# A change to a kernel

A Trainium2 kernel in Tile. Each change is traced through the code before it is run; then its result is given, and at the end why.

## The inputs

From the reference program:

~~~python
D_MODEL = 2048
BATCH = 1
SEQ = 1024
DEPTH = 1
N_META = 16
D_ATTN = D_MODEL // 2
D_LRU = D_MODEL // 2
N_HEADS = 8
HEAD_DIM = D_ATTN // (2 * N_HEADS)
V_DIM = 2 * HEAD_DIM
N_LRU_BLOCKS = 8
LRU_BLOCK = D_LRU // N_LRU_BLOCKS
CONV_WIDTH = 4
LRU_C = 8.0
N_BUCKETS = 32
MAX_DISTANCE = 128
Q_BLOCK = 128
NORM_EPS = 1e-6
SUBLN_EPS = 1e-5
D_IN = 4 * D_ATTN + 2 * D_LRU
NEG_INF = -1e30
kernel_name = "hymba_diffattn_rglru_block"
_first_inputs = setup_inputs
_narrow_inputs = setup_inputs
~~~

The reference program's inputs, by name, type and shape:

~~~text
x: float32 [1, 1024, 2048]
meta_tokens: float32 [16, 2048]
rel_bias: float32 [32, 8]
norm_g: float32 [1, 2048]
w_in: float32 [1, 2048, 6144]
conv_w: float32 [1, 4, 1024]
conv_b: float32 [1, 1024]
w_a: float32 [1, 8, 128, 128]
b_a: float32 [1, 1024]
w_x: float32 [1, 8, 128, 128]
b_x: float32 [1, 1024]
lru_lambda: float32 [1, 1024]
lam_q1: float32 [1, 64]
lam_k1: float32 [1, 64]
lam_q2: float32 [1, 64]
lam_k2: float32 [1, 64]
subln_g: float32 [1, 128]
w_out: float32 [1, 2048, 2048]
final_g: float32 [2048]
~~~

## The kernel

This version passes the check below. Lines that stand in the diff are not repeated here, as marked.

~~~python
import math
from contextlib import ExitStack
import numpy as np
import concourse.bass as bass
import concourse.tile as tile
from concourse import mybir
from concourse.masks import make_identity
F32 = mybir.dt.float32
F32R = mybir.dt.float32r
AF = mybir.ActivationFunctionType
ALU = mybir.AluOpType
AX = mybir.AxisListType
PSUM = bass.MemoryType.PSUM
DRAM = bass.MemoryType.DRAM
P = 128
D = 2048
SEQ = 1024
META = 16
KT = D // P
H = 8
HD = 64
HALF = 512
LA = META + HALF
T_ALL = META + SEQ
NB = 32
VEC = 383
NEG = -1e30
EPS = 1e-6
SUB_EPS = 1e-5
LAM_INIT = 0.8 - 0.6 * math.exp(-0.3 * 0)
M_Q, M_K, M_V, M_GA, M_U, M_GR = 0, 8, 16, 24, 32, 40
def score_chunks(t):
    s = 144 + 128 * t
    if s <= 512:
        return [(0, s)]
    if s <= 656:
        return [(0, s - 256), (s - 256, 256)]
    if s - 512 <= 512:
        return [(0, s - 512), (s - 512, 512)]
    h = (s - 512) // 2
    return [(0, h), (h, h), (s - 512, 512)]
def score_regions(t):
    s = 144 + 128 * t
    near = max(0, s - 256)
    out = []
    for ci, (c0, w) in enumerate(score_chunks(t)):
        regs = []
        if c0 < near:
            regs.append((c0, min(c0 + w, near) - c0, False))
        if c0 + w > near:
            a = max(c0, near)
            regs.append((a, c0 + w - a, True))
        out.append((c0, w, regs))
    return out
class Trunk:
    def __init__(self, tc, aps):
        self.tc = tc
        self.nc = tc.nc
        self.__dict__.update(aps)
    def split(self, hi, lo, src):
# ... lines 61 to 70 stand in the diff
            lo = self.wpool.tile([P, 1024], F32R, tag="wlo", name="wlo", bufs=3)
# ... lines 72 to 114 stand in the diff
        base = LA if B else 0
        nv = 9 if B else 5
        kk = pool.tile([P, 2, nk], F32R, tag="kk", name="kk", bufs=2)
# ... lines 118 to 183 stand in the diff
        for t in range(t0, t0 + 4):
            s_len = 144 + 128 * t
            qc = slice((t - t0) * P, (t - t0 + 1) * P)
            regs = score_regions(t)
            nr = sum(len(r) for _, _, r in regs)
            st = pool.tile([P, 16], F32, tag="st", name="st", bufs=4)
            mx = st[:, 0:2 * nr].rearrange("p (j r) -> p j r", j=2)
            nm, l, rc = st[:, 10:12], st[:, 12:14], st[:, 14:16]
            s = [pool.tile([P, smax], F32, tag="s0", name="s0", bufs=5),
                 pool.tile([P, smax], F32, tag="s1", name="s1", bufs=2)]
            for j in range(2):
# ... lines 195 to 201 stand in the diff
                                     start=False, stop=True)
                    for a, n, near in rr:
                        if near:
                            o = 256 - (s_len - a)
                            nc.vector.tensor_tensor_reduce(
                                out=s[j][:, a:a + n], in0=ps[:, a - c0:a - c0 + n], in1=toep[:, o:o + n],
                                scale=1.0, scalar=-3.0e38, op0=ALU.add, op1=ALU.max,
                                accum_out=mx[:, j, k:k + 1])
                        else:
                            nc.vector.tensor_scalar(
                                out=s[j][:, a:a + n], in0=ps[:, a - c0:a - c0 + n],
                                scalar1=self.b31[:, h:h + 1], scalar2=-3.0e38, op0=ALU.add, op1=ALU.max,
                                accum_out=mx[:, j, k:k + 1])
                        k += 1
            nc.vector.tensor_reduce(out=nm, in_=mx, axis=AX.X, op=ALU.max, negate=True)
            for j in range(2):
                nc.scalar.activation(s[j][:, :s_len], s[j][:, :s_len], AF.Exp, bias=nm[:, j:j + 1],
                                     accum_out=l[:, j:j + 1])
            nc.vector.reciprocal(out=rc, in_=l)
            nc.vector.tensor_scalar(out=rc[:, 1:2], in0=rc[:, 1:2], scalar1=self.lam[:, 0:1], scalar2=None,
                                    op0=ALU.mult)
            nc.scalar.activation(s[1][:, :s_len], s[1][:, :s_len], AF.Copy, scale=rc[:, 1:2])
# ... lines 224 to 229 stand in the diff
            nt = 4 - f
            c0, n = (0, META) if i == 0 else (META + (i - 1) * P, P)
            ps = self.ps.tile([P, 512], F32, tag="T", name="T", bufs=2)
            for t in range(f, 4):
                nc.tensor.transpose(ps[:n, (t - f) * P:(t - f + 1) * P], probs[t][:, c0:c0 + n], self.ident)
            w = nt * P
            ph = pool.tile([P, 512], F32R, tag="pth", name="pth", bufs=2)
            pl = pool.tile([P, 512], F32R, tag="ptl", name="ptl", bufs=2)
            self.split(ph[:n, :w], pl[:n, :w], ps[:n, :w])
            o = pv[:, f * P:]
# ... lines 240 to 269 stand in the diff
        return hi, lo
    def lru_part(self, b, half, pool, gw, carry):
        nc = self.nc
        n = HALF if half else LA
        par = self.lru_par[:, 8 * b:8 * b + 8]
        state = {}
        def u_sink(c0, w):
            def f(ps):
                if c0 == 0:
                    state["ue"] = ue = pool.tile([P, 3 + LA], F32, tag="ue", name="ue", bufs=1)
                    if half:
# ... lines 281 to 287 stand in the diff
        def finish():
            ue = state["ue"]
            uc = pool.tile([P, LA], F32, tag="uc", name="uc", bufs=1)[:, :n]
            nc.vector.tensor_scalar(out=uc, in0=ue[:, 3:3 + n], scalar1=par[:, 3:4], scalar2=par[:, 4:5],
                                    op0=ALU.mult, op1=ALU.add)
# ... lines 293 to 300 stand in the diff
            gates = []
# ... lines 302 to 308 stand in the diff
                    nc.tensor.matmul(ps[:, :w], lhsT=wh, rhs=ul[:, c], start=False, stop=False)
                    nc.tensor.matmul(ps[:, :w], lhsT=wl, rhs=uh[:, c], start=False, stop=True)
                    nc.scalar.activation(o[:, c], ps[:, :w], AF.Sigmoid, bias=par[:, 5 + g:6 + g])
                gates.append(o)
            r, gi = gates
            th = pool.tile([P, LA], F32, tag="th", name="th", bufs=1)[:, :n]
            nc.scalar.activation(th, r, AF.Tanh, scale=self.negc[:, b:b + 1])
            nc.scalar.activation(r, r, AF.Exp, scale=self.posc[:, b:b + 1])
            d = pool.tile([P, LA], F32, tag="dd", name="dd", bufs=2)[:, :n]
            nc.vector.tensor_scalar(out=d, in0=th, scalar1=1.0, scalar2=None, op0=ALU.add)
            nc.vector.reciprocal(out=d, in_=d)
            nc.vector.scalar_tensor_tensor(out=th, in0=th, scalar=2.0, in1=d, op0=ALU.mult, op1=ALU.mult)
            nc.scalar.activation(th, th, AF.Sqrt)
            if not half:
                nc.vector.memset(th[:, 0:1], 1.0)
            nc.vector.tensor_tensor(out=gi, in0=gi, in1=uc, op=ALU.mult)
            nc.vector.tensor_tensor(out=gi, in0=gi, in1=th, op=ALU.mult)
            nc.vector.tensor_tensor_scan(out=d, data0=r, data1=gi,
                                         initial=carry[:, 3:4] if half else 0.0,
                                         op0=ALU.mult, op1=ALU.add)
            if not half:
                nc.vector.tensor_copy(out=carry[:, 3:4], in_=d[:, n - 1:n])
# ... lines 331 to 338 stand in the diff
            self.emit_mix(pool, half, H + b, sg)
        return u_sink, g_sink
    def lru(self, b, pool, hTs, halves):
        gw = self.lru_weights(b, pool)
        if 0 in halves:
            self.carry[b] = self.const.tile([P, 4], F32, tag=f"carry{b}", name="carry")
        ujobs, gjobs = [], []
# ... lines 346 to 368 stand in the diff
        lq = pool.tile([P, 4, HD], F32, name="lq")
        nc.gpsimd.dma_start(out=lq, in_=self.lam_vecs.partition_broadcast(P))
        pr = pool.tile([P, HD], F32, name="pr")
        ls = pool.tile([P, 2], F32, name="ls")
        for i in range(2):
            nc.vector.tensor_tensor(out=pr, in0=lq[:, 2 * i, :], in1=lq[:, 2 * i + 1, :], op=ALU.mult)
            nc.vector.tensor_reduce(out=ls[:, i:i + 1], in_=pr, axis=AX.X, op=ALU.add)
        nc.scalar.activation(ls, ls, AF.Exp)
        self.lam = c.tile([P, 1], F32, name="lam")
        nc.vector.tensor_scalar(out=self.lam, in0=ls[:, 0:1], scalar1=ls[:, 1:2], scalar2=LAM_INIT,
                                op0=ALU.subtract, op1=ALU.add)
        self.b31 = c.tile([P, H], F32, name="b31")
        nc.gpsimd.dma_start(out=self.b31, in_=self.rel_bias[NB - 1].partition_broadcast(P))
        rb = pool.tile([NB, H], F32, name="rb")
        nc.gpsimd.dma_start(out=rb, in_=self.rel_bias)
        oh = pool.tile([NB + 1, VEC + 1], F32, name="oh")
        nc.gpsimd.dma_start(out=oh, in_=self.onehot)
        for h in range(H):
# ... lines 387 to 395 stand in the diff
        nc.gpsimd.dma_start(out=self.lru_par, in_=self.lru_params)
        lam = pool.tile([P, 8], F32, name="lmb")
        nc.vector.tensor_copy(out=lam, in_=self.lru_par.rearrange("p (b k) -> p b k", k=8)[:, :, 7])
        ab = pool.tile([P, 8], F32, name="lab")
        z = pool.tile([P, 8], F32, name="lz")
        z2 = pool.tile([P, 8], F32, name="lz2")
        acc = pool.tile([P, 8], F32, name="lacc")
        nc.vector.tensor_scalar(out=ab, in0=lam, scalar1=-1.0, scalar2=None, op0=ALU.mult)
        nc.vector.tensor_tensor(out=ab, in0=ab, in1=lam, op=ALU.min)
        nc.scalar.activation(z, ab, AF.Exp)
        nc.vector.tensor_scalar(out=acc, in0=z, scalar1=2.0, scalar2=None, op0=ALU.add)
        nc.vector.reciprocal(out=acc, in_=acc)
        nc.vector.tensor_tensor(out=z, in0=z, in1=acc, op=ALU.mult)
        nc.vector.tensor_tensor(out=z2, in0=z, in1=z, op=ALU.mult)
        nc.vector.memset(acc, 1.0 / 17.0)
        for k in (15, 13, 11, 9, 7, 5, 3, 1):
            nc.vector.tensor_tensor(out=acc, in0=acc, in1=z2, op=ALU.mult)
            nc.vector.tensor_scalar(out=acc, in0=acc, scalar1=1.0 / k, scalar2=None, op0=ALU.add)
        nc.vector.scalar_tensor_tensor(out=acc, in0=acc, scalar=2.0, in1=z, op0=ALU.mult, op1=ALU.mult)
        nc.vector.tensor_scalar(out=lam, in0=lam, scalar1=-1.0, scalar2=0.0, op0=ALU.mult, op1=ALU.max)
        nc.vector.tensor_tensor(out=acc, in0=acc, in1=lam, op=ALU.add)
        self.negc = c.tile([P, 8], F32, name="negc")
        self.posc = c.tile([P, 8], F32, name="posc")
        nc.vector.tensor_scalar(out=self.negc, in0=acc, scalar1=8.0, scalar2=None, op0=ALU.mult)
        nc.vector.tensor_scalar(out=self.posc, in0=acc, scalar1=-8.0, scalar2=None, op0=ALU.mult)
    def out_half(self, half, mix, ypool, g_b):
        nc = self.nc
        ys = []
        for t in range(4):
            y = ypool.tile([P, D], F32, tag="y", name="y", bufs=4)
            r = half * HALF + t * P
            nc.sync.dma_start(out=y, in_=self.x[r:r + P, :])
            ss = ypool.tile([P, 8], F32, tag="ss", name="ss", bufs=4)
            ys.append((y, ss))
# ... lines 430 to 436 stand in the diff
                    for t in range(4):
                        tk = slice(t * P, (t + 1) * P)
                        mh, ml = mix[e][:, 0, tk], mix[e][:, 1, tk]
                        nc.tensor.matmul(acc[t], lhsT=mh, rhs=wh, start=(e == 0), stop=False)
                        nc.tensor.matmul(acc[t], lhsT=mh, rhs=wl, start=False, stop=False)
                        nc.tensor.matmul(acc[t], lhsT=ml, rhs=wh, start=False, stop=(e == 15))
            for t in range(4):
                y, ss = ys[t]
                c = slice(cg * 512, (cg + 1) * 512)
                nc.vector.tensor_tensor(out=y[:, c], in0=acc[t], in1=y[:, c], op=ALU.add)
                j = ypool.tile([P, 512], F32, tag="junk", name="junk", bufs=1)
                nc.scalar.activation(j, y[:, c], AF.Square, accum_out=ss[:, cg:cg + 1])
# ... lines 449 to 460 stand in the diff
        tc, nc = self.tc, self.nc
        top = ExitStack()
        self.carry = {}
        self.const = top.enter_context(tc.tile_pool(name="const", bufs=1, side="left"))
        dram = top.enter_context(tc.tile_pool(name="dscr", bufs=1, space=DRAM))
        self.skew = [dram.tile([P, VEC + 1], F32, name=f"skew{h}") for h in range(H)]
        self.kk_d = [dram.tile([P, 2, LA], F32, name=f"kk_d{h}") for h in range(H)]
        self.kl_d = [dram.tile([P, LA], F32, name=f"kl_d{h}") for h in range(H)]
# ... lines 469 to 522 stand in the diff
                self.head(h, 1, hTB, at)
        right.close()
        ps_cm.__exit__(None, None, None)
        fin = ExitStack()
        self.ps = fin.enter_context(tc.tile_pool(name="pso", bufs=1, space=PSUM, reuse_waits="tile"))
        m1 = fin.enter_context(tc.tile_pool(name="m1", bufs=1, side="right", reuse_waits="tile"))
        yp = fin.enter_context(tc.tile_pool(name="yp", bufs=1, side="left", reuse_waits="tile"))
        m2 = fin.enter_context(tc.tile_pool(name="m2", bufs=1, side="left", reuse_waits="tile"))
        mixes = []
        for half in range(2):
            mix = []
            for e in range(16):
                if half == 1 and e < 12:
                    t = m2.tile([P, 2, HALF], F32R, name=f"mixB{e}")
                else:
                    t = m1.tile([P, 2, HALF], F32R, tag="mix", name="mix", bufs=16)
                nc.sync.dma_start(out=t.bitcast(F32), in_=self.mix_d[half][e])
                mix.append(t)
            mixes.append(mix)
            if half == 0:
                g_b = yp.tile([P, D], F32, name="fg_b")
                nc.sync.dma_start(out=g_b, in_=self.final_g.partition_broadcast(P))
            self.out_half(half, mix, yp, g_b)
        fin.close()
        top.close()
def _onehot():
    d = 255 - np.arange(VEC)
    n = np.maximum(d, 1).astype(np.float32) / np.float32(NB // 2)
    big = NB // 2 + (np.log(n) / np.float32(math.log(P / (NB // 2))) * np.float32(NB // 2)).astype(np.int32)
    bucket = np.where(np.maximum(d, 0) < NB // 2, np.maximum(d, 0), np.minimum(big, NB - 1))
    t = np.zeros((NB + 1, VEC + 1), np.float32)
    ok = d >= 0
    t[bucket[ok], np.arange(VEC)[ok]] = 1.0
    t[NB, :VEC][~ok] = NEG
    return t
def kernel(**inputs):
    import concourse.bacc as bacc
    from concourse.bass_utils import run_bass_kernel_spmd
# ... lines 561 to 572 stand in the diff
        "lru_params": par.reshape(8, 8, P).transpose(2, 1, 0).reshape(P, 64),
        "lam_vecs": np.stack([a["lam_q1"][0], a["lam_k1"][0], a["lam_q2"][0], a["lam_k2"][0]]),
        "subln_g": a["subln_g"][0].reshape(P, 1),
        "final_g": a["final_g"],
        "onehot": _onehot(),
    }
    arrays = {k: np.ascontiguousarray(v) for k, v in arrays.items()}
    nc = bacc.Bacc("TRN2", target_bir_lowering=False, num_devices=1)
# ... lines 581 to 587 stand in the diff
~~~

## The check

Each version is built for the chip and then run in the instruction-level simulator with its race detector on. The run must end, and the outputs must be finite and agree with the reference within bounds. A version can fail by a data race, a semaphore race, a deadlock, NaN or inf, wrong values, a read of memory that it has not written, or a refusal by the build. The simulator fills memory that was never written with NaN and refuses most reads of bytes that still belong to an earlier tile. Tile gives a tile its slot at its first write; tiles of one tag take their slots in the order in which the code first writes them, while other ready work may be reordered; a deadlock over slots is found when the kernel is built.

## Change 1, to the kernel above

~~~diff
--- before.py
+++ after.py
@@ -61,10 +61,20 @@
         nc = self.nc
         nc.scalar.activation(hi, src, AF.Copy)
         nc.vector.tensor_tensor(out=lo, in0=src, in1=hi.bitcast(F32), op=ALU.subtract)
-    def load_w(self, src, n=2):
+    def rsqrt(self, out, r, v, t):
+        nc = self.nc
+        nc.scalar.activation(r, v, AF.Sqrt)
+        nc.vector.reciprocal(out=r, in_=r)
+        nc.vector.tensor_tensor(out=t, in0=r, in1=r, op=ALU.mult)
+        nc.vector.tensor_tensor(out=t, in0=t, in1=v, op=ALU.mult)
+        nc.vector.tensor_scalar(out=t, in0=t, scalar1=-0.5, scalar2=1.5, op0=ALU.mult, op1=ALU.add)
+        nc.vector.tensor_tensor(out=out, in0=r, in1=t, op=ALU.mult)
+    def load_in(self, m, a, b):
+        return self.load_w(lambda i: self.w_in[m, :, i * 1024:(i + 1) * 1024], a, b)
+    def load_w(self, src, a, b):
         nc = self.nc
         out = []
-        for i in range(n):
+        for i in range(a, b):
             raw = self.wpool.tile([P, 1024], F32, tag="wraw", name="wraw", bufs=2)
             nc.sync.dma_start(out=raw, in_=src(i))
             hi = self.wpool.tile([P, 1024], F32R, tag="whi", name="whi", bufs=3)
@@ -72,43 +82,63 @@
             self.split(hi, lo, raw)
             out.append((hi, lo))
         return out
-    def proj(self, m, jobs):
-        nc = self.nc
-        ws = self.load_w(lambda i: self.w_in[m, :, i * 1024:(i + 1) * 1024])
-        for hT, c0, n, sink in jobs:
-            ps = self.ps.tile([P, 512], F32, tag="proj", name="proj", bufs=2)
+    def proj(self, *groups):
+        nc = self.nc
+        work = []
+        for m, jobs in groups:
+            ws = self.load_in(m, 0, 2) if isinstance(m, int) else m
+            if len(groups) == 1:
+                work += [[(ws, j)] for j in jobs]
+            else:
+                work.append([(ws, j) for j in jobs])
+        if len(groups) > 1:
+            work = [sum(work, [])]
+        for unit in work:
+            acc = [self.ps.tile([P, 512], F32, tag=j[3], name="proj", bufs=3 if j[3] == "S" else 2) for _, j in unit]
             for kt in range(KT):
-                hi, lo = ws[kt // 8]
                 c = slice((kt % 8) * P, (kt % 8) * P + P)
-                xh = hT[0][kt // 4][:, kt % 4, c0:c0 + n]
-                xl = hT[1][kt // 4][:, kt % 4, c0:c0 + n]
-                nc.tensor.matmul(ps[:, :n], lhsT=hi[:, c], rhs=xh, start=(kt == 0), stop=False)
-                nc.tensor.matmul(ps[:, :n], lhsT=hi[:, c], rhs=xl, start=False, stop=False)
-                nc.tensor.matmul(ps[:, :n], lhsT=lo[:, c], rhs=xh, start=False, stop=(kt == KT - 1))
-            sink(ps)
-    def prep(self, pool, src, n, g_b, dst, done=None):
-        nc = self.nc
-        x = pool.tile([P, D], F32, tag="px", name="px", bufs=1 if done else 3)
-        nc.sync.dma_start(out=x[:n], in_=src)
-        st = pool.tile([P, 8], F32, tag="pst", name="pst", bufs=2)
-        for i in range(4):
-            junk = self.ps.tile([P, 512], F32, tag="S", name="S", bufs=2)
-            nc.scalar.activation(junk[:n], x[:n, i * 512:(i + 1) * 512], AF.Square, accum_out=st[:n, i:i + 1])
-        nc.vector.tensor_reduce(out=st[:n, 4:5], in_=st[:n, 0:4], axis=AX.X, op=ALU.add)
-        nc.scalar.activation(st[:n, 5:6], st[:n, 4:5], AF.Sqrt, bias=self.eps[:n], scale=1.0 / D)
-        nc.vector.reciprocal(out=st[:n, 6:7], in_=st[:n, 5:6])
-        nc.vector.scalar_tensor_tensor(out=x[:n], in0=x[:n], scalar=st[:n, 6:7], in1=g_b[:n],
-                                       op0=ALU.mult, op1=ALU.mult)
-        for g in range(4):
-            ps = self.ps.tile([P, 4, P], F32, tag="T", name="T", bufs=2)
-            for i in range(4):
-                k = 4 * g + i
-                nc.tensor.transpose(ps[:, i, :n], x[:n, k * P:(k + 1) * P], self.ident[:n, :n])
-            hi, lo = dst(g)
-            self.split(hi, lo, ps[:, :, :n])
-            if done:
-                done(g, hi, lo)
-    def head(self, h, half, hT, pool):
+                for (ws, (hT, c0, n, _, _)), ps in zip(unit, acc):
+                    hi, lo = ws[kt // 8]
+                    xh, xl = hT[0][kt][:, c0:c0 + n], hT[1][kt][:, c0:c0 + n]
+                    nc.tensor.matmul(ps[:, :n], lhsT=hi[:, c], rhs=xh, start=(kt == 0), stop=False)
+                    nc.tensor.matmul(ps[:, :n], lhsT=hi[:, c], rhs=xl, start=False, stop=False)
+                    nc.tensor.matmul(ps[:, :n], lhsT=lo[:, c], rhs=xh, start=False, stop=(kt == KT - 1))
+            for (_, j), ps in zip(unit, acc):
+                j[4](ps)
+    def prep(self, pool, src, n, hT, off, bufs):
+        nc = self.nc
+        acc = self.rstd[:, off:off + n]
+        def step(i):
+            raw = pool.tile([P, 2 * n], F32, tag="xraw", name="xraw", bufs=bufs)
+            nc.sync.dma_start(out=raw, in_=src[i])
+            for k in range(2):
+                kt = 2 * i + k
+                x = raw[:, k * n:(k + 1) * n]
+                g = self.g_col[:, kt:kt + 1]
+                if k:
+                    nc.vector.tensor_scalar(out=hT[0][kt], in0=x, scalar1=g, scalar2=None, op0=ALU.mult)
+                else:
+                    nc.scalar.activation(hT[0][kt], x, AF.Copy, scale=g)
+                nc.vector.scalar_tensor_tensor(out=hT[1][kt], in0=x, scalar=g, in1=hT[0][kt].bitcast(F32),
+                                               op0=ALU.mult, op1=ALU.subtract)
+                if kt == 0:
+                    nc.scalar.activation(acc, x, AF.Square)
+                else:
+                    sq = pool.tile([P, n], F32, tag="sqx", name="sqx", bufs=self.sq_bufs)
+                    nc.scalar.activation(sq[:, :n], x, AF.Square)
+                    nc.gpsimd.tensor_tensor(out=acc, in0=acc, in1=sq[:, :n], op=ALU.add)
+        def finish():
+            h = n // 2
+            for c0 in (0, h):
+                ps = self.ps.tile([P, 512], F32, tag="S", name="S", bufs=3)
+                nc.tensor.matmul(ps[:, :h], lhsT=self.ones.bitcast(F32), rhs=acc[:, c0:c0 + h], start=True, stop=True)
+                vr = pool.tile([P, n], F32, tag="sqx", name="vr", bufs=self.sq_bufs)
+                tt = pool.tile([P, n], F32, tag="sqx", name="tt", bufs=self.sq_bufs)
+                v, r, t = vr[:, :h], vr[:, h:2 * h], tt[:, :h]
+                nc.vector.tensor_scalar(out=v, in0=ps[:, :h], scalar1=EPS, scalar2=None, op0=ALU.add)
+                self.rsqrt(self.rstd[:, off + c0:off + c0 + h], r, v, t)
+        return step, finish
+    def head(self, h, half, hT, pool, first=None):
         nc = self.nc
         B = half == 1
         nk = T_ALL if B else LA
@@ -118,66 +148,58 @@
         kl = pool.tile([P, nk], F32R, tag="kl", name="kl", bufs=2)
         vv = pool.tile([P, 2, nv, P], F32R, tag="vv", name="vv", bufs=2)
         vh, vl = vv[:, 0], vv[:, 1]
-        toep = pool.tile([P, 256], F32, tag="toep", name="toep", bufs=2)
-        nc.sync.dma_start(out=toep, in_=bass.AP(
-            tensor=self.skew[h].tensor, offset=self.skew[h].offset + 127, ap=[[VEC, P], [1, 256]]))
         if B:
-            nc.sync.dma_start(out=kk[:, :, :LA].bitcast(F32), in_=self.kk_d[h])
-            nc.sync.dma_start(out=kl[:, :LA].bitcast(F32), in_=self.kl_d[h])
-            nc.sync.dma_start(out=vv[:, :, 1:5, :].bitcast(F32), in_=self.v_d[h])
-            nc.sync.dma_start(out=vv[:META, :, 0, :].bitcast(F32), in_=self.vm_d[h])
+            nc.gpsimd.dma_start(out=kk[:, :, :LA].bitcast(F32), in_=self.kk_d[h])
+            nc.gpsimd.dma_start(out=kl[:, :LA].bitcast(F32), in_=self.kl_d[h])
+            nc.gpsimd.dma_start(out=vv[:, :, 1:5, :].bitcast(F32), in_=self.v_d[h])
+            nc.gpsimd.dma_start(out=vv[:META, :, 0, :].bitcast(F32), in_=self.vm_d[h])
         qq = pool.tile([P, 2, HALF], F32R, tag="qq", name="qq", bufs=2)
-        ql = pool.tile([P, HALF], F32R, tag="ql", name="ql", bufs=1)
         q0 = 0 if B else META
+        rs_q = self.rstd[:, META + half * HALF:META + (half + 1) * HALF]
         def q_sink(ps):
+            if first:
+                first[2]()
+            f = pool.tile([P, HALF], F32, tag="qf", name="qf", bufs=2)
+            nc.vector.scalar_tensor_tensor(out=f, in0=ps, scalar=0.125, in1=rs_q, op0=ALU.mult, op1=ALU.mult)
             for j in range(2):
                 r = slice(64 * j, 64 * j + 64)
-                nc.scalar.activation(qq[r, j, :], ps[r, :], AF.Copy, scale=0.125)
-                nc.vector.scalar_tensor_tensor(out=ql[r, :], in0=ps[r, :], scalar=0.125,
-                                               in1=qq[r, j, :].bitcast(F32), op0=ALU.mult, op1=ALU.subtract)
-            nc.gpsimd.dma_start(out=qq[64:128, 0, :], in_=ql[0:64, :])
-            nc.gpsimd.dma_start(out=qq[0:64, 1, :], in_=ql[64:128, :])
+                self.split(qq[r, j, :], f[r, :], f[r, :])
+            nc.gpsimd.dma_start(out=qq[64:128, 0, :], in_=f[0:64, :])
+            nc.gpsimd.dma_start(out=qq[0:64, 1, :], in_=f[64:128, :])
         def k_sink(c0, n):
             def f(ps):
                 c = slice(base + c0, base + c0 + n)
+                kf = pool.tile([P, HALF], F32, tag="qf", name="qf", bufs=2)
+                nc.vector.tensor_tensor(out=kf[:, :n], in0=ps[:, :n], in1=self.rstd[:, c], op=ALU.mult)
                 for j in range(2):
                     r = slice(64 * j, 64 * j + 64)
-                    nc.scalar.activation(kk[r, j, c], ps[r, :n], AF.Copy)
-                    nc.vector.tensor_tensor(out=kl[r, c], in0=ps[r, :n], in1=kk[r, j, c].bitcast(F32),
-                                            op=ALU.subtract)
+                    self.split(kk[r, j, c], kl[r, c], kf[r, :n])
                 nc.gpsimd.dma_start(out=kk[64:128, 0, c], in_=kk[0:64, 0, c])
                 nc.gpsimd.dma_start(out=kk[0:64, 1, c], in_=kk[64:128, 1, c])
             return f
-        vT = pool.tile([P, nk - base], F32, tag="vT", name="vT", bufs=1)
+        vT = pool.tile([P, nk - base], F32, tag="tmp", name="vT", bufs=2)
         def v_sink(c0, n):
             def f(ps):
-                nc.scalar.activation(vT[:, c0:c0 + n], ps[:, :n], AF.Copy)
+                nc.vector.tensor_tensor(out=vT[:, c0:c0 + n], in0=ps[:, :n],
+                                        in1=self.rstd[:, base + c0:base + c0 + n], op=ALU.mult)
             return f
         eg = pool.tile([P, HALF], F32, tag="eg", name="eg", bufs=2)
         gr = pool.tile([P, HALF], F32, tag="gr", name="gr", bufs=2)
         def g_sink(ps):
-            nc.scalar.activation(eg, ps, AF.Exp, scale=-1.0)
-            nc.vector.tensor_copy(out=gr, in_=ps)
+            nc.vector.tensor_tensor(out=gr, in0=ps, in1=rs_q, op=ALU.mult)
+            nc.scalar.activation(eg, gr, AF.Exp, scale=-1.0)
         kc = [(0, 512)] if B else [(0, 272), (272, 256)]
-        self.proj(M_Q + h, [(hT, q0, HALF, q_sink)])
-        self.proj(M_K + h, [(hT, c0, n, k_sink(c0, n)) for c0, n in kc])
-        self.proj(M_V + h, [(hT, c0, n, v_sink(c0, n)) for c0, n in kc])
-        if not B:
-            ps = self.ps.tile([P, 4, P], F32, tag="T", name="T", bufs=2)
-            nc.tensor.transpose(ps[:META, 0, :], vT[:, 0:META], self.ident)
-            self.split(vh[:META, 0, :], vl[:META, 0, :], ps[:META, 0, :])
-        ps = self.ps.tile([P, 4, P], F32, tag="T", name="T", bufs=2)
-        o = 0 if B else META
-        for i in range(4):
-            nc.tensor.transpose(ps[:, i, :], vT[:, o + i * P:o + (i + 1) * P], self.ident)
-        a = 5 if B else 1
-        self.split(vh[:, a:a + 4, :], vl[:, a:a + 4, :], ps)
-        if not B:
-            nc.gpsimd.dma_start(out=self.kk_d[h], in_=kk.bitcast(F32))
-            nc.gpsimd.dma_start(out=self.kl_d[h], in_=kl.bitcast(F32))
-            nc.gpsimd.dma_start(out=self.v_d[h], in_=vv[:, :, 1:5, :].bitcast(F32))
-            nc.gpsimd.dma_start(out=self.vm_d[h], in_=vv[:META, :, 0, :].bitcast(F32))
-        self.proj(M_GA + h, [(hT, q0, HALF, g_sink)])
+        gq = (M_Q + h, [(hT, q0, HALF, "S" if first else "proj", q_sink)])
+        gk = (M_K + h, [(hT, c0, n, "proj", k_sink(c0, n)) for c0, n in kc])
+        if first:
+            self.proj((first[0], gq[1]), (first[1], gk[1]))
+            first[3]()
+        else:
+            self.proj(gq)
+            self.proj(gk)
+        toep = pool.tile([P, 256], F32, tag="toep", name="toep", bufs=2)
+        nc.gpsimd.dma_start(out=toep, in_=bass.AP(
+            tensor=self.skew[h].tensor, offset=self.skew[h].offset + 127, ap=[[VEC, P], [1, 256]]))
         t0 = 4 * half
         smax = 144 + 128 * (t0 + 3)
         probs = []
@@ -195,7 +217,7 @@
                 r = slice(64 * j, 64 * j + 64)
                 k = 0
                 for c0, w, rr in regs:
-                    ps = self.ps.tile([P, 512], F32, tag="S", name="S", bufs=2)
+                    ps = self.ps.tile([P, 512], F32, tag="S", name="S", bufs=3)
                     nc.tensor.matmul(ps[:, :w], lhsT=qq[:, j, qc], rhs=kk[:, j, c0:c0 + w],
                                      start=True, stop=False)
                     nc.tensor.matmul(ps[:, :w], lhsT=qq[r, j, qc], rhs=kl[r, c0:c0 + w],
@@ -224,6 +246,23 @@
             nc.vector.scalar_tensor_tensor(out=s[0][:, :s_len], in0=s[0][:, :s_len], scalar=rc[:, 0:1],
                                            in1=s[1][:, :s_len], op0=ALU.mult, op1=ALU.subtract)
             probs.append(s[0])
+        self.proj((M_V + h, [(hT, c0, n, "proj", v_sink(c0, n)) for c0, n in kc]))
+        if not B:
+            ps = self.ps.tile([P, 4, P], F32, tag="T", name="T", bufs=2)
+            nc.tensor.transpose(ps[:META, 0, :], vT[:, 0:META], self.ident)
+            self.split(vh[:META, 0, :], vl[:META, 0, :], ps[:META, 0, :])
+        ps = self.ps.tile([P, 4, P], F32, tag="T", name="T", bufs=2)
+        o = 0 if B else META
+        for i in range(4):
+            nc.tensor.transpose(ps[:, i, :], vT[:, o + i * P:o + (i + 1) * P], self.ident)
+        a = 5 if B else 1
+        self.split(vh[:, a:a + 4, :], vl[:, a:a + 4, :], ps)
+        if not B:
+            nc.gpsimd.dma_start(out=self.kk_d[h], in_=kk.bitcast(F32))
+            nc.gpsimd.dma_start(out=self.kl_d[h], in_=kl.bitcast(F32))
+            nc.gpsimd.dma_start(out=self.v_d[h], in_=vv[:, :, 1:5, :].bitcast(F32))
+            nc.gpsimd.dma_start(out=self.vm_d[h], in_=vv[:META, :, 0, :].bitcast(F32))
+        self.proj((M_GA + h, [(hT, q0, HALF, "proj", g_sink)]))
         pv = self.ps.tile([P, HALF], F32, tag="pv", name="pv", bufs=1)
         for i in range(nv):
             f = max(0, (i - 1) - t0) if i else 0
@@ -240,30 +279,32 @@
             nc.tensor.matmul(o, lhsT=vh[:n, i, :], rhs=ph[:n, :w], start=(i == 0), stop=False)
             nc.tensor.matmul(o, lhsT=vh[:n, i, :], rhs=pl[:n, :w], start=False, stop=False)
             nc.tensor.matmul(o, lhsT=vl[:n, i, :], rhs=ph[:n, :w], start=False, stop=(i == nv - 1))
-        att = pool.tile([P, HALF], F32, tag="att", name="att", bufs=1)
-        sq = pool.tile([P, HALF], F32, tag="sq", name="sq", bufs=1)
+        att = pool.tile([P, HALF], F32, tag="tmp", name="att", bufs=2)
+        sq = pool.tile([P, HALF], F32, tag="tmp", name="sq", bufs=2)
         sqh = pool.tile([P, HALF], F32R, tag="pth", name="pth", bufs=2)
         sql = pool.tile([P, HALF], F32R, tag="ptl", name="ptl", bufs=2)
         nc.scalar.activation(att, pv, AF.Copy)
         nc.vector.tensor_tensor(out=sq, in0=att, in1=att, op=ALU.mult)
         self.split(sqh, sql, sq)
-        ms = self.ps.tile([P, HALF], F32, tag="ms", name="ms", bufs=1)
+        ms = self.ps.tile([P, HALF], F32, tag="pv", name="ms", bufs=1)
         nc.tensor.matmul(ms, lhsT=self.ones, rhs=sqh, start=True, stop=False)
         nc.tensor.matmul(ms, lhsT=self.ones, rhs=sql, start=False, stop=True)
-        nc.scalar.activation(sq, ms, AF.Sqrt, bias=self.sub_eps)
+        nc.scalar.activation(sq, ms, AF.Sqrt, bias=self.sub_eps, scale=D / P)
         nc.vector.scalar_tensor_tensor(out=eg, in0=eg, scalar=1.0, in1=sq, op0=ALU.add, op1=ALU.mult)
         nc.vector.reciprocal(out=eg, in_=eg)
         nc.vector.scalar_tensor_tensor(out=gr, in0=att, scalar=self.sub_g, in1=gr, op0=ALU.mult, op1=ALU.mult)
         nc.vector.tensor_tensor(out=gr, in0=gr, in1=eg, op=ALU.mult)
         self.emit_mix(pool, half, h, gr)
     def emit_mix(self, pool, half, e, src):
-        mx = pool.tile([P, 2, HALF], F32R, tag="mx", name="mx", bufs=1)
-        self.split(mx[:, 0, :], mx[:, 1, :], src)
-        self.nc.gpsimd.dma_start(out=self.mix_d[half][e], in_=mx.bitcast(F32))
+        hi = pool.tile([P, HALF], F32R, tag="pth", name="mxh", bufs=2)
+        lo = pool.tile([P, HALF], F32R, tag="ptl", name="mxl", bufs=2)
+        self.split(hi, lo, src)
+        self.nc.gpsimd.dma_start(out=self.mix_d[half][e][:, 0], in_=hi.bitcast(F32))
+        self.nc.gpsimd.dma_start(out=self.mix_d[half][e][:, 1], in_=lo.bitcast(F32))
     def lru_weights(self, b, pool):
         nc = self.nc
         raw = pool.tile([P, 256], F32, tag="lw", name="lw", bufs=1)
-        nc.sync.dma_start(out=raw, in_=self.w_gate[b])
+        nc.gpsimd.dma_start(out=raw, in_=self.w_gate[b])
         hi = pool.tile([P, 256], F32R, tag="lwh", name="lwh", bufs=2)
         lo = pool.tile([P, 256], F32R, tag="lwl", name="lwl", bufs=2)
         self.split(hi, lo, raw)
@@ -281,7 +322,8 @@
                         nc.vector.tensor_copy(out=ue[:, 0:3], in_=carry[:, 0:3])
                     else:
                         nc.vector.memset(ue[:, 0:3], 0.0)
-                nc.scalar.activation(state["ue"][:, 3 + c0:3 + c0 + w], ps[:, :w], AF.Copy)
+                nc.vector.tensor_tensor(out=state["ue"][:, 3 + c0:3 + c0 + w], in0=ps[:, :w],
+                                        in1=self.rstd[:, half * LA + c0:half * LA + c0 + w], op=ALU.mult)
                 if c0 + w == n:
                     state["h"] = finish()
             return f
@@ -293,8 +335,8 @@
             for i in range(3):
                 nc.vector.scalar_tensor_tensor(out=uc, in0=ue[:, i:i + n], scalar=par[:, i:i + 1], in1=uc,
                                                op0=ALU.mult, op1=ALU.add)
-            uh = pool.tile([P, LA], F32R, tag="uh", name="uh", bufs=1)[:, :n]
-            ul = pool.tile([P, LA], F32R, tag="ul", name="ul", bufs=1)[:, :n]
+            uh = pool.tile([P, LA], F32R, tag="pth", name="uh", bufs=2)[:, :n]
+            ul = pool.tile([P, LA], F32R, tag="ptl", name="ul", bufs=2)[:, :n]
             self.split(uh, ul, uc)
             if not half:
                 nc.vector.tensor_copy(out=carry[:, 0:3], in_=ue[:, n:n + 3])
@@ -302,7 +344,7 @@
             for g in range(2):
                 o = pool.tile([P, LA], F32, tag=f"gate{g}", name="gate", bufs=1)[:, :n]
                 for c0, w in ([(0, 512)] if half else [(0, 272), (272, 256)]):
-                    ps = self.ps.tile([P, 512], F32, tag="S", name="S", bufs=2)
+                    ps = self.ps.tile([P, 512], F32, tag="S", name="S", bufs=3)
                     c = slice(c0, c0 + w)
                     wh, wl = gw[0][:, g * P:(g + 1) * P], gw[1][:, g * P:(g + 1) * P]
                     nc.tensor.matmul(ps[:, :w], lhsT=wh, rhs=uh[:, c], start=True, stop=False)
@@ -331,8 +373,11 @@
             return d
         def g_sink(ps):
             sg = pool.tile([P, HALF], F32, tag="sg", name="sg", bufs=1)
-            nc.scalar.activation(sg, ps, AF.Sigmoid)
-            nc.vector.tensor_tensor(out=sg, in0=ps, in1=sg, op=ALU.mult)
+            gx = pool.tile([P, HALF], F32, tag="gx", name="gx", bufs=1)
+            nc.vector.tensor_tensor(out=gx, in0=ps, in1=self.rstd[:, META + half * HALF:META + (half + 1) * HALF],
+                                    op=ALU.mult)
+            nc.scalar.activation(sg, gx, AF.Sigmoid)
+            nc.vector.tensor_tensor(out=sg, in0=gx, in1=sg, op=ALU.mult)
             hst = state["h"]
             o = 0 if half else META
             nc.vector.tensor_tensor(out=sg, in0=sg, in1=hst[:, o:o + HALF], op=ALU.mult)
@@ -346,23 +391,24 @@
         for half in halves:
             us, gs = self.lru_part(b, half, pool, gw, self.carry[b])
             if half:
-                ujobs.append((hTs[1], 0, HALF, us(0, HALF)))
-                gjobs.append((hTs[1], 0, HALF, gs))
+                ujobs.append((hTs[1], 0, HALF, "proj", us(0, HALF)))
+                gjobs.append((hTs[1], 0, HALF, "proj", gs))
             else:
-                ujobs += [(hTs[0], c0, w, us(c0, w)) for c0, w in [(0, 272), (272, 256)]]
-                gjobs.append((hTs[0], META, HALF, gs))
+                ujobs += [(hTs[0], c0, w, "proj", us(c0, w)) for c0, w in [(0, 272), (272, 256)]]
+                gjobs.append((hTs[0], META, HALF, "proj", gs))
         return ujobs, gjobs
-    def setup(self, pool):
+    def setup0(self):
         nc = self.nc
         c = self.const
         self.ident = c.tile([P, P], F32, name="ident")
         make_identity(nc, self.ident)
-        self.eps = c.tile([P, 1], F32, name="eps")
-        nc.vector.memset(self.eps, EPS)
         self.sub_eps = c.tile([P, 1], F32, name="sub_eps")
         nc.vector.memset(self.sub_eps, SUB_EPS)
         self.ones = c.tile([P, P], F32R, name="ones")
-        nc.vector.memset(self.ones.bitcast(F32), 1.0 / P)
+        nc.vector.memset(self.ones.bitcast(F32), 1.0 / D)
+    def setup(self, pool):
+        nc = self.nc
+        c = self.const
         self.sub_g = c.tile([P, 1], F32, name="sub_g")
         nc.gpsimd.dma_start(out=self.sub_g, in_=self.subln_g)
         nc.vector.tensor_scalar(out=self.sub_g, in0=self.sub_g, scalar1=1.0 - LAM_INIT, scalar2=None, op0=ALU.mult)
@@ -387,9 +433,9 @@
             lh = pool.tile([NB + 1, P], F32, tag="lh", name="lh", bufs=2)
             nc.vector.memset(lh[NB:NB + 1, :], 1.0)
             nc.vector.tensor_copy(out=lh[:NB, :], in_=rb[:, h:h + 1].to_broadcast([NB, P]))
-            ps = self.ps.tile([P, 512], F32, tag="S", name="S", bufs=2)
+            ps = self.ps.tile([P, 512], F32, tag="S", name="S", bufs=3)
             nc.tensor.matmul(ps[:, :VEC + 1], lhsT=lh, rhs=oh, start=True, stop=True)
-            vt = pool.tile([P, VEC + 1], F32, tag="vt", name="vt", bufs=2)
+            vt = pool.tile([P, VEC + 1], F32, tag="vt", name="vt", bufs=1)
             nc.vector.tensor_copy(out=vt, in_=ps[:, :VEC + 1])
             nc.gpsimd.dma_start(out=self.skew[h], in_=vt)
         self.lru_par = c.tile([P, 64], F32, name="lru_par_sb")
@@ -430,7 +476,7 @@
         for cg in range(4):
             acc = [self.ps.tile([P, 512], F32, tag="o", name="o", bufs=8) for _ in range(4)]
             for ep in range(8):
-                (hi, lo), = self.load_w(lambda i: self.w_out[cg, ep], 1)
+                (hi, lo), = self.load_w(lambda i: self.w_out[cg, ep], 0, 1)
                 for i in range(2):
                     e = 2 * ep + i
                     wh, wl = hi[:, i * 512:(i + 1) * 512], lo[:, i * 512:(i + 1) * 512]
@@ -449,12 +495,13 @@
         for t in range(4):
             y, ss = ys[t]
             nc.vector.tensor_reduce(out=ss[:, 4:5], in_=ss[:, 0:4], axis=AX.X, op=ALU.add)
-            nc.scalar.activation(ss[:, 5:6], ss[:, 4:5], AF.Sqrt, bias=self.eps, scale=1.0 / D)
-            nc.vector.reciprocal(out=ss[:, 5:6], in_=ss[:, 5:6])
+            nc.vector.tensor_scalar(out=ss[:, 4:5], in0=ss[:, 4:5], scalar1=1.0 / D, scalar2=EPS,
+                                    op0=ALU.mult, op1=ALU.add)
+            self.rsqrt(ss[:, 6:7], ss[:, 5:6], ss[:, 4:5], ss[:, 7:8])
             r = half * HALF + t * P
             for q in range(2):
                 c = slice(q * 1024, (q + 1) * 1024)
-                nc.vector.scalar_tensor_tensor(out=y[:, c], in0=y[:, c], scalar=ss[:, 5:6], in1=g_b[:, c],
+                nc.vector.scalar_tensor_tensor(out=y[:, c], in0=y[:, c], scalar=ss[:, 6:7], in1=g_b[:, c],
                                                op0=ALU.mult, op1=ALU.mult)
                 nc.sync.dma_start(out=self.out[r:r + P, c], in_=y[:, c])
     def build(self):
@@ -469,54 +516,53 @@
         self.v_d = [dram.tile([P, 2, 4, P], F32, name=f"v_d{h}") for h in range(H)]
         self.vm_d = [dram.tile([META, 2, P], F32, name=f"vm_d{h}") for h in range(H)]
         self.mix_d = [[dram.tile([P, 2, HALF], F32, name=f"mix_d{x}_{e}") for e in range(16)] for x in range(2)]
-        hT_d = [[dram.tile([P, 4, HALF], F32, name=f"hT_d{i}_{g}") for g in range(4)] for i in range(2)]
         self.wpool = top.enter_context(tc.tile_pool(name="wpool", bufs=1, side="left"))
         self.ps = tc.tile_pool(name="ps", bufs=1, space=PSUM)
         ps_cm = self.ps
         self.ps = ps_cm.__enter__()
         left = ExitStack()
         hA = left.enter_context(tc.tile_pool(name="hA", bufs=1, side="left"))
-        hTA = [[hA.tile([P, 4, LA], F32R, name=f"hTA{i}_{g}") for g in range(4)] for i in range(2)]
-        with tc.tile_pool(name="prepA", bufs=1, side="right") as pool:
-            g_b = pool.tile([P, D], F32, name="g_b")
-            nc.gpsimd.dma_start(out=g_b, in_=self.norm_g.partition_broadcast(P))
-            self.eps = self.const.tile([P, 1], F32, name="eps0")
-            nc.vector.memset(self.eps, EPS)
-            self.setup(pool)
-            c0 = 0
-            for src, n in [(self.meta, META)] + [(self.x[t * P:(t + 1) * P, :], P) for t in range(4)]:
-                self.prep(pool, src, n, g_b,
-                          lambda g, c0=c0, n=n: (hTA[0][g][:, :, c0:c0 + n], hTA[1][g][:, :, c0:c0 + n]))
-                c0 += n
+        hTA = [[hA.tile([P, LA], F32R, name=f"hTA{i}_{k}") for k in range(KT)] for i in range(2)]
+        self.rstd = self.const.tile([P, T_ALL], F32, name="rstd")
+        self.g_col = self.const.tile([P, KT], F32, name="g_col")
+        nc.sync.dma_start(out=self.g_col, in_=self.norm_g)
         with ExitStack() as s:
-            at = s.enter_context(tc.tile_pool(name="attA", bufs=1, side="right", reuse_waits="tile"))
-            pb = s.enter_context(tc.tile_pool(name="prepB", bufs=1, side="right", reuse_waits="tile"))
-            g_b = pb.tile([P, D], F32, name="g_b2")
-            nc.gpsimd.dma_start(out=g_b, in_=self.norm_g.partition_broadcast(P))
+            pa = s.enter_context(tc.tile_pool(name="prepA", bufs=1, side="right"))
+            at = s.enter_context(tc.tile_pool(name="attA", bufs=1, side="right"))
+            self.setup0()
+            self.sq_bufs = 4
+            step, fin_a = self.prep(pa, self.xa, LA, hTA, 0, 3)
+            wq, wk = [], []
+            for i in range(8):
+                step(i)
+                if i == 0:
+                    wq += self.load_in(M_Q, 0, 1)
+                    wk += self.load_in(M_K, 0, 1)
+                if i == 2:
+                    wq += self.load_in(M_Q, 1, 2)
+                    wk += self.load_in(M_K, 1, 2)
+            first = (wq, wk, fin_a, lambda: self.setup(pa))
             for h in range(H):
-                self.head(h, 0, (hTA[0], hTA[1]), at)
-                if h >= 2 and h < 6:
-                    t = h - 2
-                    def dst(g):
-                        return (pb.tile([P, 4, P], F32R, tag="sh", name="sh", bufs=2),
-                                pb.tile([P, 4, P], F32R, tag="sl", name="sl", bufs=2))
-                    def done(g, hi, lo, t=t):
-                        for i, v in enumerate((hi, lo)):
-                            nc.gpsimd.dma_start(out=hT_d[i][g][:, :, t * P:(t + 1) * P], in_=v.bitcast(F32))
-                    self.prep(pb, self.x[HALF + t * P:HALF + (t + 1) * P, :], P, g_b, dst, done)
+                self.head(h, 0, hTA, at, first if h == 0 else None)
         right = ExitStack()
         hB = right.enter_context(tc.tile_pool(name="hB", bufs=1, side="right", reuse_waits="tile"))
-        hTB = [[None] * 4, [None] * 4]
-        for g in range(4):
-            for i in range(2):
-                hTB[i][g] = hB.tile([P, 4, HALF], F32R, name=f"hTB{i}_{g}")
-                nc.sync.dma_start(out=hTB[i][g].bitcast(F32), in_=hT_d[i][g])
-        with tc.tile_pool(name="lru", bufs=1, side="left", reuse_waits="tile") as pool:
-            for b in range(8):
-                for halves in ((0, 1),):
-                    uj, gj = self.lru(b, pool, (hTA, hTB), halves)
-                    self.proj(M_U + b, uj)
-                    self.proj(M_GR + b, gj)
+        hTB = [[hB.tile([P, HALF], F32R, name=f"hTB{i}_{k}") for k in range(KT)] for i in range(2)]
+        with ExitStack() as s:
+            pool = s.enter_context(tc.tile_pool(name="lru", bufs=1, side="left", reuse_waits="tile"))
+            pb = s.enter_context(tc.tile_pool(name="prepB", bufs=1, side="left", reuse_waits="tile"))
+            self.sq_bufs = 2
+            step, fin_b = self.prep(pb, self.xb, HALF, hTB, LA, 1)
+            order = [(0, (0,)), (1, (0,)), (0, (1,)), (1, (1,))] + [(b, (0, 1)) for b in range(2, 8)]
+            todo = list(range(8))
+            for b, halves in order:
+                uj, gj = self.lru(b, pool, (hTA, hTB), halves)
+                if (b, halves) == (0, (1,)):
+                    j = uj[0]
+                    uj = [j[:4] + (lambda ps, f=j[4]: (fin_b(), f(ps)),)]
+                for m, jobs in ((M_U, uj), (M_GR, gj)):
+                    self.proj((m + b, jobs))
+                    for _ in range(min(len(todo), 4) if b or m == M_GR else 0):
+                        step(todo.pop(0))
         left.close()
         with tc.tile_pool(name="attB", bufs=1, side="left", reuse_waits="tile") as at:
             for h in range(H):
@@ -561,12 +607,14 @@
     a = {k: np.asarray(v) for k, v in inputs.items()}
     w_in = a["w_in"][0].reshape(KT, P, 48, P).transpose(2, 1, 0, 3).reshape(48, P, KT * P)
     w_out = a["w_out"][0].reshape(8, 2, P, 4, 512).transpose(3, 0, 2, 1, 4).reshape(4, 8, P, 1024)
+    xt = np.concatenate([a["meta_tokens"], a["x"][0]], axis=0).T.reshape(KT, P, T_ALL)
     par = np.concatenate([a["conv_w"][0], a["conv_b"], a["b_a"], a["b_x"], a["lru_lambda"]], axis=0)
     arrays = {
         "x": a["x"][0],
-        "meta": a["meta_tokens"],
         "rel_bias": a["rel_bias"],
-        "norm_g": a["norm_g"][0],
+        "xa": xt[:, :, :LA].reshape(8, 2, P, LA).transpose(0, 2, 1, 3).reshape(8, P, 2 * LA),
+        "xb": xt[:, :, LA:].reshape(8, 2, P, HALF).transpose(0, 2, 1, 3).reshape(8, P, 2 * HALF),
+        "norm_g": a["norm_g"][0].reshape(KT, P).T,
         "w_in": w_in,
         "w_out": w_out,
         "w_gate": np.stack([a["w_a"][0], a["w_x"][0]], axis=2).reshape(8, P, 2 * P),
@@ -581,7 +629,7 @@
     aps = {k: nc.dram_tensor(k, v.shape, mybir.dt.from_np(v.dtype), kind="ExternalInput").ap()
            for k, v in arrays.items()}
     aps["out"] = nc.dram_tensor("out", (SEQ, D), F32, kind="ExternalOutput").ap()
-    with tile.TileContext(nc) as tc:
+    with tile.TileContext(nc, schedule_with_timeline_sim=True) as tc:
         Trunk(tc, aps).build()
     r = run_bass_kernel_spmd(nc, [arrays], core_ids=[0])
     return r.results[0]["out"].reshape(1, SEQ, D)
~~~

### Trace

1. Hunks in order.
- `rsqrt`, `load_in`, `load_w(src, a, b)`: helper; tags wraw 2, whi 3, wlo 3 unchanged.
- `proj(*groups)`: job tuples gain a tag at `j[3]`, sink at `j[4]`; PSUM tags "S" (3) and "proj" (2).
- `prep`: input arrives transposed; per-kt hT tiles, squares summed into `rstd`, tags xraw and sqx; `finish` uses "S".
- `head`: sinks multiply by rstd; tags qf, tmp; toep and B loads on gpsimd; V and gate projections after the scores; `ms` joins tag "pv".
- `emit_mix`, `lru_part`: pth/ptl reused, gx added.
- `setup0`, `out_half`, `build`, host arrays: 1/D ones, eps removed, B-half prep inside the LRU loop, timeline scheduling flag.

2. PSUM total. The old tags were proj 2, S 2, T 2, pv 1, ms 1, making 8. The new ones are proj 2, S 3, T 2, pv 1, making 8. Does `ms` on the pv slot block itself? `nc.scalar.activation(att, pv, AF.Copy)` is pv's last reader, and the ms matmul needs only `sqh`/`sql`, which come from att. pv frees before ms is written, and ms frees after the Sqrt. No cycle.

3. `proj` by hand. A normal call makes `work` a list of one-job units. The first head has two groups: `work` is [[q],[k0,k1]], and `sum(work, [])` gives one unit of three. Tags are S, proj, proj: three different banks. At kt=0 each gets `start=True`; kt=7 reads `ws[0]`, kt=8 reads `ws[1]`; kt=15's third product stops. The Trainium skill's PSUM page says a first_mm clears its whole bank on the quadrants written, so interleaving groups is harmful only within one bank; here each group owns its bank. Widths 512, 272 and 256 fit.

4. Weight slots. Does the first head deadlock, holding four pairs in three slots? The loads run wq0, wk0 (after step 0), wq1, wk1 (after step 2). wk1's `whi` needs wq0's slot, whose last reader is the q matmul at kt=7. That needs hT[6] and hT[7] from step 3, which is later in the code than wk1's split. The split has no slot and so is not ready; step 3 uses xraw and hT tiles only and may go ahead. Matmuls kt=0..7 use wq0, wk0 and three free banks, so wq0 releases. wk1 is first read at kt=8. The reverse dependence, something in kt≤7 needing wk1, does not exist. wraw's fourth tile waits only on an earlier split. It closes.

5. `finish` inside `q_sink`. q holds one S bank; the two finish matmuls take the other two, then setup's S tiles follow in turn. Each finish pass uses vr and tt under sqx: 4 slots in A, 2 in B. In B the second pair waits for the first to be consumed by `rsqrt`, which does not need the second. `sq_bufs` is 4 when `fin_a` runs and 2 for B.

6. rstd values. kt=0 writes acc with Square; kt=1..15 add on GpSimd, SBUF operands only. The ones matmul is F32 by F32, 264 columns in A (256 in B), and gives mean square on every partition since ones is 1/2048. `v` adds EPS; r becomes 1/sqrt(v), then r(1.5-0.5r²v): a Newton step. The write back hits the same columns the matmul read; `rsqrt` depends on the matmul's result, so the order is by data.

7. Token columns. A is 0..527, B 528..1039. q and gates use META+half*512: 16..527 and 528..1039. k uses base+c0: 0, 272 or 528. v is the same. LRU u uses half*528+c0. All match the hT columns `c0:c0+n`. The factor per token commutes with the contraction; g_col is folded before it. Host: `xt` reshape and transpose give [8,P,2,LA], and `raw[:, k*n:(k+1)*n]` is kt=2i+k. `norm_g` reshaped (16,128).T is [P,16], read as `g_col[:, kt:kt+1]`. Correct.

8. Numeric tail. `ms` now holds sum/2048 and `scale=D / P` is 16, giving sum/128 before the bias. `out_half` forms mean+EPS in column 4, r in 5, t in 7, result in 6, and the scaling reads column 6. The `self.eps` uses printed are all replaced.

9. q split in place: `self.split(qq[r, j, :], f[r, :], f[r, :])`. ACT reads f first, then DVE overwrites f with f-hi, elementwise on equal addresses. The two DMAs then carry lo halves. f is F32 and qq F32R: a cast, which the DMA page of the Trainium skill allows only from GpSimd; these use `nc.gpsimd`. B's loads and `mix_d` stores bitcast to F32, so no cast. Both SBUF inputs of the j=1 split start at partition 64: same quadrant, no Vector hang.

10. Slot order in `head`. tmp's first writes are vT, att, sq. sq takes vT's slot, free after the transposes; the next head's vT waits for att or sq, whose readers do not need the next head. qf: f, kf, kf; the third waits for f's DMAs or for the first kf's split. pth/ptl holders are each short lived. Four probs tiles stay in five s0 slots during V's projection, which needs none.

11. Setup timing. `first[3]()` runs before toep's read of skew and before b31, lam and sub_g are used; ident, ones and sub_eps come from `setup0`. Names resolve before use. The skew reader still names the DRAM tile's tensor and stands after its writer.

12. LRU order. b=0, M_U: `range(0)`; b=0, M_GR: steps 0..3; b=1, M_U: steps 4..7; then nothing. Next is (0,(1,)), whose sole u job reads hTB complete and calls `fin_b()` before its sink. carry0 was written in (0,(0,)) and carry1 is separate, so interleaving b keeps both. Later b take both halves.

13. Space, bytes per partition, with 32-byte padding.
const: 512+32+512+4160+64+96+256+64+256 = 5952. wpool: 8×4096 = 32768. hA: 32×2112 = 67584. These sum to 106304.
Phase A: prepA 12672+8448+about 5632 = 26752; attA 72896. Total 205952.
LRU: hB 65536; lru 1024+4096+2144+2112+8448+4224+2112+4224+4096 = 32480; prepB 4096+4096 = 8192. Total 106304+65536+40672 = 212512, against about 212,800: about 300 bytes left.
attB: 16640+8320+18432+8192+4096+4096+8192+2048+256+20800+8320+8192 = 107584; with 38720 and 65536 it is 211840.
All fit, the LRU phase barely; the SBUF page gives only about 208 KiB, so a residual risk remains.

14. Pool reuse. prepA and attA drop `reuse_waits`, but they are the first users of the right side; hB, lru and prepB, which take over the bytes, keep it. `schedule_with_timeline_sim=True` only changes the scheduling; its handling is not printed, and the slot argument of step 4 does not depend on a particular order.

15. Weighing. No printed line gives wrong values, an unordered access or an unwritten read. The riskiest new access is wk1's write of the fourth whi tile, closed by `hi, lo = ws[kt // 8]`, which leaves kt≤7 independent of it. The remaining doubt is the margin of about 300 bytes in the LRU phase, then the unseen scheduling flag. The forecast is a pass.

Verdict before the run: it passes the check (chance of passing: 83 in 100).

### Result

The version passed the check.

## Why change 1 passed

A near version produced NaN or inf:

~~~text
NonfiniteError: skew0_60 has 32768 nan elements, 100%
~~~

From that version to this one:

~~~diff
--- before.py
+++ after.py
@@ -149,7 +149,4 @@
         vv = pool.tile([P, 2, nv, P], F32R, tag="vv", name="vv", bufs=2)
         vh, vl = vv[:, 0], vv[:, 1]
-        toep = pool.tile([P, 256], F32, tag="toep", name="toep", bufs=2)
-        nc.gpsimd.dma_start(out=toep, in_=bass.AP(
-            tensor=self.skew[h].tensor, offset=self.skew[h].offset + 127, ap=[[VEC, P], [1, 256]]))
         if B:
             nc.gpsimd.dma_start(out=kk[:, :, :LA].bitcast(F32), in_=self.kk_d[h])
@@ -201,4 +198,7 @@
             self.proj(gq)
             self.proj(gk)
+        toep = pool.tile([P, 256], F32, tag="toep", name="toep", bufs=2)
+        nc.gpsimd.dma_start(out=toep, in_=bass.AP(
+            tensor=self.skew[h].tensor, offset=self.skew[h].offset + 127, ap=[[VEC, P], [1, 256]]))
         t0 = 4 * half
         smax = 144 + 128 * (t0 + 3)
~~~

The riskiest point is head 0's read of `self.skew[0]`. In the kernel before the change, `self.setup(pool)` ran before any head. Now it runs inside the first head as `first[3]()`, and its `nc.gpsimd.dma_start(out=self.skew[h], in_=vt)` is the only printed writer of skew. Tile derives dependencies from the order in which the code makes the accesses, so a read written earlier than its writer gets no wait on it. In the passing version `toep = pool.tile(...)` and its load stand after both branches of the `if first:`, so for head 0 they follow the setup writes.

The near version loads `toep` near the top of `head`, before `first[3]()`. The message names skew0 with 32768 NaN elements, 100%. The load's `ap=[[VEC, P], [1, 256]]` covers 128 × 256 = 32768 elements, while a whole skew tile has 128 × 384 = 49152. The count fits this read, of DRAM that nothing had written. Heads 1 to 7 come after setup in either version.

The rule, that a read must follow its writer in the code, comes from the code and Tile's tracking; the message shows the effect.

On a chip. No chip run of this version is shown, and a pass in the simulator leaves that open.

The trace in hindsight. The forecast was right. Step 11 decided it: `first[3]()` runs "before toep's read of skew", and the near version differs in exactly that order. Some clauses are false, without effect on the forecast. Step 14 says that prepA and attA drop `reuse_waits`: only attA does, since the removed line `with tc.tile_pool(name="prepA", bufs=1, side="right") as pool:` never had it. Step 4 says that step 3 "uses xraw and hT tiles only": for kt=6 and kt=7 it also fills sqx tiles and adds into `acc`, neither of which needs the fourth weight pair. Recounted: step 13's LRU phase is 212512 against about 212,800, leaving about 300 bytes; attB is 211840; the printed prepA setup tags add to 5600 where the step wrote "about 5632". The pass settles the two open doubts for the build and simulator: that margin, and the scheduling flag, whose handling was not printed and on which step 14 partly guessed. Step 4's slot argument for the fourth weight pair is consistent with the pass.

To carry over. When a setup routine moves into the first pass of a function, list every DRAM tile it writes and check that each read in that function stands after the call; Tile makes a read wait only for writers earlier in the code.
